# A change to a kernel

A Trainium2 kernel in raw Bass. Each change is traced through the code before it is run; then its result is given, and at the end why.

## The inputs

From the reference program:

~~~python
D_MODEL = 1024
BATCH = 1
SEQ = 512
DEPTH = 2
DEC_BATCH = 1
DEC_SEQ = 256
PAST_LEN = 128
N_META = 16
BLOCK = 128
WINDOW = 128
N_HEADS = 8
N_KV_HEADS = 2
GQA_GROUP = N_HEADS // N_KV_HEADS
HEAD_DIM = 64
Q_DIM = N_HEADS * HEAD_DIM
KV_DIM = N_KV_HEADS * HEAD_DIM
POOL_DIM = D_MODEL // 2
POOL_WINDOWS = (2, 4, 8, 16)
N_POOL_GROUPS = len(POOL_WINDOWS)
POOL_GROUP = POOL_DIM // N_POOL_GROUPS
IN_DIM = Q_DIM + 2 * KV_DIM + POOL_DIM
MIX_DIM = Q_DIM + POOL_DIM
N_FOURIER_GROUPS = 4
FOURIER_GROUP = D_MODEL // N_FOURIER_GROUPS
D_FF = 2816
N_EVEN = (DEPTH + 1) // 2
N_ODD = DEPTH // 2
EPS = 1e-6
NEG_INF = -1e30
kernel_name = "hybrid_bidir_swa_pool_fnet_encoder"
_drawn_inputs = setup_inputs
def setup_inputs(seed: int = 0) -> dict:
    key = jax.random.key(seed)
    ks = jax.random.split(key, 20)
    f32 = jnp.float32
    def nrm(k, shape, scale):
        return jax.random.normal(k, shape, f32) * scale
    def gain(k, shape):
        return 1.0 + 0.02 * jax.random.normal(k, shape, f32)
    return {
        "x_prompt": nrm(ks[0], (BATCH, SEQ, D_MODEL), 1.0),
        "x_sample": nrm(ks[1], (DEC_BATCH, DEC_SEQ, D_MODEL), 1.0),
        "meta_tokens": nrm(ks[2], (N_META, D_MODEL), 1.0),
        "norm_ffn1": gain(ks[3], (DEPTH, D_MODEL)),
        "ffn1_w_gate": nrm(ks[4], (DEPTH, D_MODEL, D_FF), D_MODEL ** -0.5),
        "ffn1_w_up": nrm(ks[5], (DEPTH, D_MODEL, D_FF), D_MODEL ** -0.5),
        "ffn1_w_down": nrm(ks[6], (DEPTH, D_FF, D_MODEL), D_FF ** -0.5),
        "norm_mix": gain(ks[7], (DEPTH, D_MODEL)),
        "w_in_ap": nrm(ks[8], (N_EVEN, D_MODEL, IN_DIM), D_MODEL ** -0.5),
        "attn_sink": nrm(ks[9], (N_EVEN, N_HEADS), 0.5),
        "pool_w": nrm(ks[10], (N_EVEN, N_POOL_GROUPS, POOL_GROUP, POOL_GROUP), POOL_GROUP ** -0.5),
        "pool_scale": gain(ks[11], (N_EVEN, POOL_DIM)),
        "w_out_ap": nrm(ks[12], (N_EVEN, MIX_DIM, D_MODEL), MIX_DIM ** -0.5),
        "w_out_fourier": nrm(ks[13], (N_ODD, D_MODEL, D_MODEL), D_MODEL ** -0.5),
        "norm_ffn2": gain(ks[14], (DEPTH, D_MODEL)),
        "ffn2_w_gate": nrm(ks[15], (DEPTH, D_MODEL, D_FF), D_MODEL ** -0.5),
        "ffn2_w_up": nrm(ks[16], (DEPTH, D_MODEL, D_FF), D_MODEL ** -0.5),
        "ffn2_w_down": nrm(ks[17], (DEPTH, D_FF, D_MODEL), D_FF ** -0.5),
        "norm_final": gain(ks[18], (D_MODEL,)),
    }
def setup_inputs(seed=0):
    import zlib
    import numpy as np
    out = dict(_drawn_inputs(seed))
    spreads = {}
    factors = {'norm_ffn1': 5.222,
     'norm_mix': 3.657,
     'attn_sink': 60.352,
     'pool_scale': 5.024,
     'norm_ffn2': 6.078,
     'norm_final': 8.391}
    for name, (base, spread) in spreads.items():
        noise = np.random.default_rng([zlib.crc32(name.encode()), seed]).standard_normal(out[name].shape)
        drawn = base * np.exp(spread * noise) if base else spread * noise
        out[name] = __import__('jax').numpy.asarray(drawn.astype(out[name].dtype))
    for name, factor in factors.items():
        out[name] = (out[name] * factor).astype(out[name].dtype)
    return out
~~~

## The kernel

This version passes the check below. Parts that the changes do not touch are left out, as marked.

~~~python
from contextlib import ExitStack
from dataclasses import dataclass
import numpy as np
import concourse.bass as bass
from concourse import mybir
from concourse.alu_op_type import AluOpType as ALU
P = 128
D_MODEL, D_FF, N_META = 1024, 2816, 16
L_PROMPT, L_SAMPLE = 512 + N_META, 256 + N_META
SEQS = ((0, L_PROMPT), (L_PROMPT, L_SAMPLE))
T = L_PROMPT + L_SAMPLE
TH = T // 2
KD = D_MODEL // P
KP = KD // 2
FF_TILES = D_FF // P
# ... lines 16 to 56 left out
NORMS = ("ffn1_0", "mix_0", "ffn2_0", "ffn1_1", "mix_1", "ffn2_1", "final")
NORM_FFN = {"ffn1_0": 0, "ffn2_0": 1, "ffn1_1": 2, "ffn2_1": 3}
N_FFN = 4
# ... lines 60 to 68 left out
CHUNK_AT = (0, 4, 8, 12, 16)
# ... lines 70 to 74 left out
FORM_OF = ("B11", "T1", "T2", "B22", "T3", "B21", "N4")
FORM_AT = {"B11": 0, "B21": 1, "B22": 2, "T1": 3, "T2": 4, "T3": 5, "N4": 6, "B12": 6}
# ... lines 77 to 79 left out
DOWN_ADDS = (("A", 0, 0), ("B", 1, 1), ("A", 0, 1), ("B", 0, 1), ("A", 1, 1), ("C", 0, 0), ("A", 1, 0))
ACT_FORMS = ("B11", "T1", "T2", "B22", "B21", "N4")
ACT_SUMS = ("T1", "T3", "T2", "N4")
TAKEN_BY = {"B11": "T1", "T2": "T2", "B22": "T2", "B21": "N4"}
# ... lines 84 to 90 stand in the diff
NS = 6
SUM_AHEAD, HI_AHEAD, LO_AHEAD = 5, 4, 3
# ... lines 93 to 119 left out
GU = [[0] * FF_TILES for _ in range(N_FFN)]
DS = [[[0] * GROUPS for _ in range(PLAIN_CHUNK)] for _ in range(N_FFN)]
DN = [[0] * (2 * KD if f == ENDING[0] else KD) for f in range(N_FFN)]
WIN, WOUT, WF = [], [], []
# ... lines 124 to 142 left out
def plan_strassen(what):
    of = {name: plan_load((*what, name), QUARTER) for name in ("A21", "A11", "A22", "A12")}
    first = len(W_UNITS)
# ... lines 146 to 151 left out
    for name, kind in (("A11", "S3"), ("A21", "S3"), ("A22", "S1"), ("A12", "S4")):
        LAST_SUM[of[name]] = SUM_AT[first + WEIGHT_OF.index(kind)]
    return first
def parts_of(n):
    return (3, n - 3)
# ... lines 157 to 163 stand in the diff
            else:
                GU[f][j] = plan_strassen(("gate_up", f, j))
            if c and j == CHUNK_AT[c]:
# ... lines 167 to 203 left out
    LO_AT.append(_n)
TILES = ((0, 2, 4, 6, 1, 3, 5, 7),) + (tuple(range(KD)),) * (N_FFN - 1)
# ... lines 206 to 222 stand in the diff
    return N_ACT * f + len(ACT_FORMS) * N_PAIRS + t + 1
def act_sum_at(f, c, k, name):
    return len(ACT_SUMS) * (N_PAIRS * f + 2 * c + k) + ACT_SUMS.index(name) + 1
def down_at(f, c, g):
    return N_DOWN * f + GROUPS * c + g
# ... lines 228 to 233 stand in the diff
    odd = (j - CHUNK_AT[c]) % 2 == 1
    return False, not odd, odd
# ... lines 236 to 242 stand in the diff
        _n += 2 if _j + 1 == FF_TILES else 1
        SCALED_AT.append(_n)
def build(nc, x, gains, sinks, ident_in, alibi_in, alibi_end_in, sink_end_in, edges_in, pool_w_in,
# ... lines 246 to 259 left out
    def as32(ap):
        return ap.bitcast(f32)
# ... lines 262 to 264 left out
    gain = sb("gain", [P, len(NORMS) * KD + 4])
# ... lines 266 to 269 left out
    rstd = sb("rstd", [P, T])
# ... lines 271 to 273 left out
    (w_lo, xf_hi, xf_lo, act_hi, act_lo, g0, g1, up, p5) = scope([
        ("w_lo", [P, NS, QUARTER], f32r),
        ("xf_hi", [P, 7, KP, TH], f32r), ("xf_lo", [P, 7, KP, TH], f32r),
        ("act_hi", [P, 7, 2, TH], f32r), ("act_lo", [P, 7, 2, TH], f32r),
        ("g0", [P, T], f32), ("g1", [P, T], f32), ("up", [P, T], f32), ("p5", [P, TH], f32)])
    gate = (g0, g1)
    (w_sum, _, xf32, _, act32, square_g, sum_sq_g) = scope([
        ("w_sum", [P, NS, QUARTER], f32),
        ("xfh32", [P, 7, KP, TH], f32), ("xf32", [P, 7, KP, TH], f32),
        ("acth32", [P, 7, 2, TH], f32), ("act32", [P, 7, 2, TH], f32),
        ("square_g", [P, T], f32), ("sum_sq_g", [P, T], f32)])
# ... lines 285 to 343 left out
    def two(ap):
        return ap.rearrange("p (b t) -> p b t", b=2)
# ... lines 346 to 358 left out
    unit_done = sem("unit_done")
# ... lines 360 to 373 left out
    down_added = sem("down_added")
    in_evac = sem("in_evac")
    out_added = sem("out_added")
    four_added = sem("four_added")
    t1_gained = sem("t1_gained")
    form_added = sem("form_added")
    form_hi = sem("form_hi")
    form_ready = sem("form_ready")
# ... lines 382 to 384 left out
    sum_done = sem("sum_done")
# ... lines 386 to 391 left out
    rstd_done = sem("rstd_done")
# ... lines 393 to 398 left out
    y_out = sem("y_out")
    block = ctx.enter_context(nc.Block())
# ... lines 401 to 406 stand in the diff
    def plain_of(i):
        return (xn_hi, xn_lo) if i == NORMS.index("mix_0") else (fx_hi, fx_lo)
    BCAST_NORMS = [0, 1, 2, 3, 5, 6]
# ... lines 410 to 413 left out
        at = LOADS[u.of[u.kind]].at + u.at
        return raw[:, at:at + u.cols]
    def quarter(u, name):
        at = LOADS[u.of[name]].at
        return raw[:, at:at + QUARTER]
    def table(r, cols, rows=P):
        at = LOADS[TABLES[r]].at
# ... lines 421 to 473 left out
        for half, (t0, t1) in enumerate(END_TOKENS):
# ... lines 475 to 530 left out
    def _(pool):
# ... lines 532 to 550 left out
        def low_parts(a, b):
            for n in range(a, b):
                if n in LOW_AT:
                    u = W_UNITS[n]
                    pool.wait_ge(negative_done, NEGATIVE_AT[n])
# ... lines 556 to 562 stand in the diff
        network(0, "ffn1_0")
        pool.wait_ge(unit_done, WIN[0])
# ... lines 565 to 637 left out
    def _(act):
        A = nc.scalar
# ... lines 640 to 656 left out
        def weights_to(k, limit=N_UNITS):
            while made[0] < N_UNITS and HI_ORDER[made[0]] < limit and due(HI_ORDER[made[0]]) <= k + HI_AHEAD:
                weight_hi(HI_ORDER[made[0]])
                made[0] += 1
        def table_part(r):
# ... lines 662 to 666 left out
            else:
# ... lines 668 to 670 left out
                A.activation(cs_hi[0:rows, a:b], table(r, b - a, rows), ACT.Copy).then_inc(table_hi, 1)
        def squares(i, n, m):
            square, sum_sq = sums_of(i, n)
            if n == 0:
                if i:
# ... lines 676 to 682 stand in the diff
        def plain_hi(i, m):
            A.activation(plain_of(i)[0][:, m, :], h[:, m, :], ACT.Copy,
                         scale=gain[:, i * KD + m:i * KD + m + 1]).then_inc(xn_hi_done, 1)
        def block_high(f, m):
            i, k = norm_of_ffn(f), m // 2
            for half, c, t, n in token_parts(f):
                name = (("B11", "B12"), ("B21", "B22"))[m % 2][half]
                last = A.activation(xf_hi[:, FORM_AT[name], k, c:c + n], h[:, m, t:t + n], ACT.Copy,
                                    scale=gain[:, i * KD + m:i * KD + m + 1])
            last.then_inc(form_hi, 1)
        def t1_gain(f):
            i, C, at = norm_of_ffn(f), FFN_COLS[f], FORM_AT["T1"]
            act.wait_ge(form_added, added_at(f, "T1"))
            for k in range(KP):
                last = A.activation(xf32[:, at, k, 0:C], xf32[:, at, k, 0:C], ACT.Copy,
                                    scale=gain[:, i * KD + 2 * k:i * KD + 2 * k + 1])
            last.then_inc(t1_gained, 1)
# ... lines 700 to 710 stand in the diff
            A.activation(xf_hi[:, at, :, 0:C], source[:, :, 0:C], ACT.Copy).then_inc(form_hi, 1)
# ... lines 712 to 728 stand in the diff
            A.activation(g[:, 0:W], g[:, 0:W], ACT.Silu).then_inc(silu_done, 1)
        def act_high(J):
            f, j = divmod(J, FF_TILES)
            t, W = j - CHUNK_AT[PLAIN_CHUNK], 2 * FFN_COLS[f]
            act.wait_ge(prod_done, J + 1)
            A.activation(plain_hi_act[:, t, 0:W], plain_act[:, t, 0:W], ACT.Copy).then_inc(act_hi_done, 1)
        def act_form_high(J, name):
            f, j = divmod(J, FF_TILES)
            c = CHUNK_OF[j]
            k, C, at, source = (j - CHUNK_AT[c]) // 2, FFN_COLS[f], ACT_AT[name], ACT32_AT[name]
            if name in ("B11", "B21"):
                act.wait_ge(prod_done, J + 1)
            else:
                act.wait_ge(act_summed, act_sum_at(f, c, k, "T3" if name == "B22" else name))
            n = 2 if name == "B22" else 1
            A.activation(act_hi[:, at:at + n, k, 0:C], act32[:, source:source + n, k, 0:C], ACT.Copy)\
# ... lines 745 to 787 stand in the diff
            if m == 0:
                act.wait_ge(stat_done, i)
            elif m > 1:
                act.wait_ge(sum_done, 7 * i + 6 * half + m - 1)
# ... lines 792 to 802 left out
                weights_to(n + 1)
            end_square(D, 2 * KD - 1)
# ... lines 805 to 813 stand in the diff
                    last, after_down = j == FF_TILES - 1, t == 1 and c > 0
                    plain, even, odd = kind_of(j - 1)
                    weights_to(n0)
                    act.wait_ge(unit_done, n0 + 1)
# ... lines 818 to 824 stand in the diff
                    if S:
                        act.wait_ge(up2_done, S)
                    A.activation(p5[:, 0:C], banks[:, SUM53, 0:C], ACT.Copy).then_inc(copied, 1)
                    weights_to(n0 + 2)
                    act.wait_ge(unit_done, n0 + 3)
# ... lines 830 to 832 left out
                    if even:
                        act_form_high(J - 1, "B11")
                    weights_to(n0 + 3)
# ... lines 836 to 841 stand in the diff
                    if last:
                        act.wait_ge(scaled, SCALED_AT[J] - 1)
                        A.activation(g[:, C:W], g[:, C:W], ACT.Silu)
# ... lines 845 to 945 left out
        for at in range((NQ - 2) // 2, len(ATT_TILES)):
# ... lines 947 to 955 left out
            norm_tile(norm_of("ffn2_0"), m)
# ... lines 957 to 990 left out
    def _(dve):
        V = nc.vector
# ... lines 993 to 1000 left out
                ins = V.tensor_tensor(out, quarter(u, "A21"), quarter(u, "A22"), ALU.add)
# ... lines 1002 to 1008 left out
                ins = V.tensor_tensor(out, quarter(u, "A21"), quarter(u, "A11"), ALU.subtract)
# ... lines 1010 to 1016 left out
        def weights_to(k, limit=N_UNITS):
            while made[0] <= min(k + LO_AHEAD, limit - 1):
                while summed[0] <= min(made[0] - LO_AHEAD + SUM_AHEAD, limit - 1):
                    if W_UNITS[summed[0]].kind[0] == "S":
                        weight_sum(summed[0])
                    summed[0] += 1
                if made[0] not in LOW_AT:
                    weight_lo(made[0])
                made[0] += 1
# ... lines 1026 to 1035 left out
        def add_square(i, n):
            square, sum_sq = sums_of(i, n)
            if n:
                dve.wait_ge(sq_done, i * KD + n + 1)
                if n > 1:
                    dve.wait_ge(sum_done, 7 * i + n - 1)
                V.tensor_tensor(sum_sq[:, :], sum_sq[:, :], square[:, :], ALU.add).then_inc(sum_done, 1)
# ... lines 1043 to 1046 left out
        def block_low(f, m):
            i, k = norm_of_ffn(f), m // 2
            dve.wait_ge(form_hi, block_at(f, m))
            for half, c, t, n in token_parts(f):
                at = FORM_AT[(("B11", "B12"), ("B21", "B22"))[m % 2][half]]
                last = V.scalar_tensor_tensor(xf_lo[:, at, k, c:c + n], h[:, m, t:t + n],
                                              gain[:, i * KD + m:i * KD + m + 1],
                                              as32(xf_hi[:, at, k, c:c + n]), ALU.mult, ALU.subtract)
            last.then_inc(form_ready, 1)
        def t1_sum(f):
            first = FFN_TOKENS[f][0][0][0]
            for half, c, t, n in token_parts(f):
                if half:
                    last = V.tensor_tensor(xf32[:, FORM_AT["T1"], :, c:c + n], h[:, 0:KD:2, t:t + n],
                                           h[:, 0:KD:2, first + c:first + c + n], ALU.subtract)
# ... lines 1062 to 1068 stand in the diff
                    if half:
                        last = V.scalar_tensor_tensor(xf32[:, FORM_AT["T2"], k, c:c + n],
                                                      h[:, 2 * k + 1, t:t + n], gain[:, g:g + 1],
# ... lines 1072 to 1074 left out
        def less_t2(f, name):
# ... lines 1076 to 1080 left out
            for k in range(KP):
                m = 2 * k + (1 if name == "N4" else 0)
                out = n4[:, k, 0:C] if name == "N4" else xf32[:, FORM_AT[name], k, 0:C]
                last = V.scalar_tensor_tensor(out, h[:, m, t:t + C], gain[:, i * KD + m:i * KD + m + 1],
                                              xf32[:, FORM_AT["T2"], k, 0:C], ALU.mult, ALU.subtract)
            last.then_inc(form_added, 1)
        def form_low(f, name):
            C, at = FFN_COLS[f], FORM_AT[name]
            dve.wait_ge(form_hi, sum_form_at(f, name))
# ... lines 1090 to 1113 stand in the diff
                for s, (rows, at) in enumerate(FT):
                    c = slice(0, 5) if s == 0 else slice(5, 8)
                    last = V.tensor_scalar(var[0:rows, c], banks[0:rows, STAT, c], 1.0 / D_MODEL,
                                           EPS, ALU.mult, ALU.add)
            else:
                last = V.tensor_scalar(var[0:100, :], banks[0:100, STAT, 0:KD], 1.0 / D_MODEL, EPS,
                                       ALU.mult, ALU.add)
            last.then_inc(var_done, 1)
        def diagonal(i):
            dve.wait_ge(rstd_tok_done, i + 1)
            dve.wait_ge(const_in, 32)
            V.tensor_tensor(diag[0:100, :].rearrange("p (k t) -> p k t", k=KD),
                            ident[0:100, None, 0:100].to_broadcast([100, KD, 100]),
                            rstd_tok[0:100, :, None].to_broadcast([100, KD, 100]),
                            ALU.mult).then_inc(diag_done, 1)
        def spread(i):
            b = BCAST_NORMS.index(i) + 1
            dve.wait_ge(bcast_done, b)
            cols = FFN_COLS[NORM_FFN[NORMS[i]]] if NORMS[i] in NORM_FFN else TH
            V.tensor_copy(two(rstd[:, 0:2 * cols]), banks[:, AUX:AUX + 2, 0:cols])\
                .then_inc(rstd_done, 1)
            dve.wait_ge(rstd_done, b)
# ... lines 1136 to 1148 left out
        def ffn(f, norm_before, norm_after):
# ... lines 1150 to 1155 left out
            def up_second(J):
                S = strassen_before(J)
# ... lines 1158 to 1160 left out
                V.tensor_tensor(up[:, C:W], up[:, C:W], r2, ALU.mult).then_inc(up2_scaled, 1)
            def scale_gate(j, S):
                dve.wait_ge(g1_done, S)
                dve.wait_ge(g2_done, S)
                V.tensor_tensor(gate[j % 2][:, 0:W], gate[j % 2][:, 0:W], rstd[:, 0:W], ALU.mult).then_inc(scaled, 1)
# ... lines 1166 to 1180 stand in the diff
            def act_sum(j, J, name):
                c = CHUNK_OF[j]
                k = (j - CHUNK_AT[c]) // 2
# ... lines 1184 to 1194 left out
            def act_form_low(j, name):
# ... lines 1196 to 1210 left out
            def down_adds(c, g, q):
                d, (name, row, half) = down_at(f, c, g), DOWN_ADDS[q]
                for mu in range(2):
# ... lines 1214 to 1224 left out
                    for _, c0, t, n in parts:
                        last = V.scalar_tensor_tensor(h[:, m, t:t + n], banks[:, bank, c0:c0 + n], 0.5,
                                                      h[:, m, t:t + n], ALU.mult, ALU.add)
                    last.then_inc(strassen_added, 1)
            def plain_gate(j, J):
                base, n = plain_bank(j), GU[f][j]
                kinds = LEAD_OF[j]
                dve.wait_ge(unit_done, n + kinds.index("A12") + 1)
                V.tensor_tensor(two(gate[j % 2][:, 0:W]), banks[:, base:base + 2, 0:C], two(rstd[:, 0:W]),
                                ALU.mult).then_inc(scaled, 1)
                dve.wait_ge(unit_done, n + kinds.index("A22") + 1)
                V.tensor_tensor(two(up[:, 0:W]), banks[:, base + 2:base + 4, 0:C], two(rstd[:, 0:W]),
# ... lines 1237 to 1294 stand in the diff
                for part, c, t, n in token_parts(f):
                    if part == half:
                        last = V.scalar_tensor_tensor(h[:, m, t:t + n], banks[:, 4 + step % 4, c:c + n], 0.5,
                                                      h[:, m, t:t + n], ALU.mult, ALU.add)
                last.then_inc(down_added, 1)
# ... lines 1300 to 1326 left out
            def ending():
# ... lines 1328 to 1339 left out
                end_add(2 * KD - 1)
                end_variance(1)
# ... lines 1342 to 1375 stand in the diff
                    if even:
# ... lines 1377 to 1383 stand in the diff
                    if even:
                        act_form_low(j - 1, "B11")
                    if odd:
# ... lines 1387 to 1392 stand in the diff
                        up_second(J)
                    if odd:
# ... lines 1395 to 1400 stand in the diff
                        dve.wait_ge(g1_done, S + 1)
                        V.tensor_tensor(g[:, 0:C], g[:, 0:C], r1, ALU.mult).then_inc(scaled, 1)
# ... lines 1403 to 1433 left out
            for m in range(KD):
                n = DN[f][m]
                weights_to(n, limit)
                if m:
                    dve.wait_ge(unit_done, DN[f][m - 1] + 2)
                    add_to_h(f, m - 1).then_inc(down_added, 1)
                    norm_tile(norm_after, m - 1)
                weights_to(n + 1, limit)
            n = DN[f][KD - 1] + 2
            if f == 2:
# ... lines 1444 to 1453 stand in the diff
            norm_tile(0, m)
            if n in (1, 5):
# ... lines 1456 to 1550 left out
        for at in range((NQ - 4) // 2, len(ATT_TILES)):
            tile_lo(at)
        for g in range(4):
            dve.wait_ge(mix_hi_done, len(ATT_TILES) + g + 1)
            V.tensor_tensor(mx_lo[:, 4 + g, :], u_pad[:, g, 0:T], as32(mx_hi[:, 4 + g, :]), ALU.subtract)\
                .then_inc(mix_ready, 1)
        for m in range(KD):
# ... lines 1558 to 1567 stand in the diff
        table_part(2)
        cd = pd = 0
# ... lines 1570 to 1591 left out
        for m in range(KD):
            even, odd = banks[:, 4 + 2 * (m % 2), :], banks[:, 5 + 2 * (m % 2), :]
# ... lines 1594 to 1617 left out
    def _(pe):
# ... lines 1619 to 1640 left out
        def square_block(n, bank, x_hi, x_lo, before=None):
# ... lines 1642 to 1650 left out
        def statistics(i):
            pe.wait_ge(sum_done, 7 * i + 7)
            pe.wait_ge(setup_done, 2)
            tiles = [(100 * k, 100) for k in range(KD)]
            if i == norm_of("mix_1"):
                tiles = [(t0, rows) for t0, rows, _ in FT_TILES]
            for k, (t0, rows) in enumerate(tiles):
                ins = M.matmul(banks[0:rows, STAT, k:k + 1], sums_of(i, 0)[1][:, t0:t0 + rows], ones[:, 0:1],
                               start=True, stop=True)
            ins.then_inc(stat_done, 1)
        def broadcast(i):
            pe.wait_ge(diag_done, BCAST_NORMS.index(i) + 1)
            halves = FFN_TOKENS[NORM_FFN.get(NORMS[i], 1)]
            for half, bank_runs in enumerate(halves):
                c = 0
                for t, n in bank_runs:
                    ins = M.matmul(banks[:, AUX + half, c:c + n], ones[0:100, :],
                                   diag[0:100, t:t + n], start=True, stop=True)
                    c += n
            ins.then_inc(bcast_done, 1)
        def ffn(f, norm_before):
            C = FFN_COLS[f]
            def product(j, q):
                n, J, name = GU[f][j] + q, f * FF_TILES + j, PRODUCTS[q]
                S = strassen_before(J)
                weights_ready(n)
                if q == 0 and j > 1 and j - 1 in CHUNK_AT:
                    pe.wait_ge(strassen_added, added_down(down_at(f, CHUNK_OF[j], 0) - 1, PRODUCTS.index("P2"), 1))
                if name == "P1":
                    bank = j % 2
# ... lines 1681 to 1691 stand in the diff
                    pe.wait_ge(copied, 4 * S + 2)
# ... lines 1693 to 1704 stand in the diff
                    M.matmul(out, a_hi, b_lo, start=False, stop=False, skip_group_check=True)
                    ins = M.matmul(out, a_lo, b_hi, start=False, stop=k == KP - 1, skip_group_check=True)
                ins.then_inc(unit_done, 1)
            def plain_unit(j, u):
# ... lines 1709 to 1739 left out
            def down_group(c, g):
                d, n0 = down_at(f, c, g), DS[f][c][g]
                J = f * FF_TILES + CHUNK_AT[c + 1] + 1
                S = strassen_before(J)
# ... lines 1744 to 1773 left out
            def ending(c):
                D = f * KD
                for step, n0 in enumerate(DN[f]):
# ... lines 1777 to 1782 left out
                    for part, n_part in enumerate(parts_of(CHUNKS[c])):
# ... lines 1784 to 1791 left out
                        ins.then_inc(unit_done, 1)
                    if step == KD:
                        end_statistics(0)
                    if step == KD + 2:
# ... lines 1796 to 1818 stand in the diff
            if f == ENDING[0]:
                ending(PLAIN_CHUNK)
# ... lines 1821 to 1939 left out
        for at in range(len(ATT_TILES) - 2, len(ATT_TILES)):
# ... lines 1941 to 2077 left out
        lead = w.shape[:-2]
# ... lines 2079 to 2138 left out
~~~

## The check

Each version is built for the chip and then run in the instruction-level simulator with its race detector on. The run must end, and the outputs must be finite and agree with the reference within bounds. A version can fail by a data race, a semaphore race, a deadlock, NaN or inf, wrong values, a read of memory that it has not written, or a refusal by the build. The simulator fills memory that was never written with NaN and refuses most reads of bytes that still belong to an earlier tile. The race detector takes semaphore waits and drains, with what follows from them, as order. Queue order serves between TensorE's matmuls and transposes, except in the row-tile case below; on another engine it does not order a compute instruction's write after an earlier compute instruction's read, whatever the distance. It also counts as data races, when nothing orders them, two engines on one PSUM bank and 32-partition quadrant, reads included; two matmuls from different row tiles of one tiling mode into one bank and quadrant; and two Pool instructions in which different Q7 cores both read or both write the same 16 partitions, the cores being counted from each operand's start partition. A wait on an engine's compute instruction covers its earlier compute instructions. Most reads of SBUF or PSUM bytes last written under another tensor's name are refused, padding included.

## Change 1, to the kernel above

~~~diff
--- before.py
+++ after.py
@@ -84,7 +84,7 @@
 N_PAIRS = CHUNK_AT[PLAIN_CHUNK] // 2
 N_ACT = len(ACT_FORMS) * N_PAIRS + CMAX
 N_DOWN = GROUPS * PLAIN_CHUNK
-LEAD = 2
+LEADS = (2, 0, 0, 2)
 LEAD_OF = (("A11", "A21", "A12", "A22"), ("A11", "A12", "A21", "A22"))
 QUARTER = KP * P
 QUARTER_AT = {"A11": 0, "A21": QUARTER, "A12": 2 * QUARTER, "A22": 3 * QUARTER}
@@ -157,7 +157,7 @@
 def plan_ffn(f):
     for c, n in enumerate(CHUNKS):
         for j in range(CHUNK_AT[c], CHUNK_AT[c] + n):
-            if j < LEAD:
+            if j < LEADS[f]:
                 GU[f][j] = len(W_UNITS)
                 for name in LEAD_OF[j]:
                     plan_raw(("gate_up", f, j, name), QUARTER, name)
@@ -206,17 +206,24 @@
 EARLY = (1, 2)
 WARM_UP = 20
 SUMS = ("T1", "T2", "T3", "N4")
-N_FORM = KD + len(SUMS)
+PAIR_FORMS = {"B11": 1, "T1": 2, "B21": 3, "B22": 3, "T2": 4, "T3": 4, "N4": 4}
+ADD_ORDER = ("T1", "T2", "N4", "T3")
+FORMS_BEFORE = [sum(4 * KP if g in EARLY else KD + len(SUMS) for g in range(f)) for f in range(N_FFN + 1)]
+ADDED_BEFORE = [sum(4 * KP if g in EARLY else len(SUMS) for g in range(f)) for f in range(N_FFN + 1)]
+GAINED_BEFORE = [sum(KP if g in EARLY else 1 for g in range(f)) for f in range(N_FFN + 1)]
 def block_at(f, m):
-    return N_FORM * f + TILES[f].index(m) + 1
+    return FORMS_BEFORE[f] + TILES[f].index(m) + 1
 def sum_form_at(f, name):
-    return N_FORM * f + KD + SUMS.index(name) + 1
+    return FORMS_BEFORE[f] + KD + SUMS.index(name) + 1
+def pair_form_at(f, k, name):
+    return FORMS_BEFORE[f] + 4 * k + PAIR_FORMS[name]
 def added_at(f, name):
-    order = SUMS if f in EARLY else ("T1", "T2", "N4", "T3")
-    return len(SUMS) * f + order.index(name) + 1
+    return ADDED_BEFORE[f] + ADD_ORDER.index(name) + 1
+def pair_added_at(f, k, name):
+    return ADDED_BEFORE[f] + 4 * k + SUMS.index(name) + 1
 def strassen_before(J):
     f, j = divmod(J, FF_TILES)
-    return f * (FF_TILES - LEAD) + max(0, j - LEAD)
+    return sum(FF_TILES - LEADS[g] for g in range(f)) + max(0, j - LEADS[f])
 def act_at(f, c, k, name):
     return N_ACT * f + len(ACT_FORMS) * (2 * c + k) + ACT_FORMS.index(name) + 1
 def plain_act_at(f, t):
@@ -228,6 +235,8 @@
 def added_down(d, q, mu):
     return 2 * len(DOWN_ADDS) * d + 2 * q + mu + 1
 def kind_of(j):
+    if j < 0:
+        return False, False, False
     c = CHUNK_OF[j]
     if c == PLAIN_CHUNK:
         return True, False, False
@@ -236,7 +245,7 @@
 def down_bank(d, name, mu):
     return {"A": 4 + 2 * (d % 2), "B": 2, "C": 0}[name] + mu
 def plain_bank(j):
-    return 4 * ((LEAD - j) % 2)
+    return 4 * (j % 2)
 SCALED_AT, _n = [], 0
 for _f in range(N_FFN):
     for _j in range(FF_TILES):
@@ -401,6 +410,8 @@
     def norm_of(stage):
         return NORMS.index(stage)
     def sums_of(i, n):
+        if NORM_FFN.get(NORMS[i]) in EARLY:
+            return up, rstd
         return (squares_x[n % 3], sum_sq_x) if NORMS[i] in NORM_FFN else (square_g, sum_sq_g)
     def norm_of_ffn(f):
         return NORMS.index(("ffn1_0", "ffn2_0", "ffn1_1", "ffn2_1")[f])
@@ -556,7 +567,7 @@
                     pool.dma_start(w_lo[:, n % NS, 0:u.cols], source(LOADS[u.of[u.kind]].what),
                                    accum_op=ALU.add).then_inc(low_made[n % NS], 16)
         def network(f, name):
-            first = GU[f][0] + (6 if f in EARLY else 8)
+            first = GU[f][0] + 8
             low_parts(GU[f][0], first)
             power(norm_of(name))
             low_parts(first, DN[f][0])
@@ -676,7 +687,7 @@
                     act.wait_ge(stat_done, i)
                 A.activation(sum_sq[:, :], h[:, m, :], ACT.Square).then_inc(sq_done, 1)
             else:
-                ahead = 3 if NORMS[i] in NORM_FFN else 1
+                ahead = 3 if NORMS[i] in NORM_FFN and NORM_FFN[NORMS[i]] not in EARLY else 1
                 if n > ahead:
                     act.wait_ge(sum_done, 7 * i + n - ahead)
                 A.activation(square[:, :], h[:, m, :], ACT.Square).then_inc(sq_done, 1)
@@ -700,11 +711,11 @@
         def form_high(f, name):
             C, at = FFN_COLS[f], FORM_AT[name]
             if name == "T1":
-                act.wait_ge(t1_gained, f + 1)
+                act.wait_ge(t1_gained, GAINED_BEFORE[f] + 1)
             else:
                 act.wait_ge(form_added, added_at(f, name))
             if name == "N4":
-                act.wait_ge(unit_done, GU[f][LEAD - 1] + LEAD_OF[LEAD - 1].index("A21") + 1)
+                act.wait_ge(unit_done, GU[f][1] + LEAD_OF[1].index("A21") + 1)
                 source = n4
             else:
                 source = xf32[:, at, :, :]
@@ -712,17 +723,34 @@
         def norm_tile(i, m):
             if NORMS[i] in NORM_FFN:
                 f = NORM_FFN[NORMS[i]]
-                block_high(f, m)
                 if f in EARLY:
+                    pair_high(f, m)
                     squares(i, m, m)
+                else:
+                    block_high(f, m)
             else:
                 if i != norm_of("final"):
                     plain_hi(i, m)
                 squares(i, m, m)
+        def pair_high(f, m):
+            k, odd = divmod(m, 2)
+            g = gain[:, norm_of_ffn(f) * KD + m:norm_of_ffn(f) * KD + m + 1]
+            t2 = xf32[:, FORM_AT["T2"], k, :]
+            if odd:
+                A.activation(xf_hi[:, FORM_AT["B21"]:FORM_AT["B22"] + 1, k, :], two(h[:, m, :]), ACT.Copy, scale=g)\
+                    .then_inc(form_hi, 1)
+                act.wait_ge(form_added, pair_added_at(f, k, "N4"))
+                A.activation(xf_hi[:, FORM_AT["T2"]:FORM_AT["N4"] + 1, k, :],
+                             xf32[:, FORM_AT["T2"]:FORM_AT["N4"] + 1, k, :], ACT.Copy).then_inc(form_hi, 1)
+            else:
+                A.activation(xf_hi[:, FORM_AT["B11"], k, :], h[:, m, 0:TH], ACT.Copy, scale=g).then_inc(form_hi, 1)
+                act.wait_ge(form_added, pair_added_at(f, k, "T1"))
+                A.activation(t2, t2, ACT.Copy, scale=g).then_inc(t1_gained, 1)
+                act.wait_ge(t1_gained, GAINED_BEFORE[f] + k + 1)
+                A.activation(xf_hi[:, FORM_AT["T1"], k, :], t2, ACT.Copy).then_inc(form_hi, 1)
         def late_squares(f, n0, n1):
-            if f not in EARLY:
-                for n in range(n0, n1):
-                    squares(norm_of_ffn(f), n, TILES[f][n])
+            for n in range(n0, n1):
+                squares(norm_of_ffn(f), n, TILES[f][n])
         def silu(J):
             W, g = 2 * FFN_COLS[J // FF_TILES], gate[J % FF_TILES % 2]
             act.wait_ge(scaled, SCALED_AT[J])
@@ -745,43 +773,24 @@
                 .then_inc(act_hi_done, 1)
         def lead(f):
             n0, n1, J = GU[f][0], GU[f][1], f * FF_TILES
-            early = f in EARLY
             weights_to(n0)
-            if early:
-                t1_gain(f)
-                weights_to(n0 + 1)
-                form_high(f, "T1")
-                weights_to(n0 + 2)
-                form_high(f, "T2")
-                weights_to(n0 + 3)
-                form_high(f, "T3")
-            else:
-                late_squares(f, 0, 4)
-                weights_to(n0 + 1)
-                late_squares(f, 4, KD)
-                t1_gain(f)
-                weights_to(n0 + 2)
-                form_high(f, "T1")
-                weights_to(n0 + 3)
-                form_high(f, "T2")
+            late_squares(f, 0, 4)
+            weights_to(n0 + 1)
+            late_squares(f, 4, KD)
+            t1_gain(f)
+            weights_to(n0 + 2)
+            form_high(f, "T1")
+            weights_to(n0 + 3)
+            form_high(f, "T2")
             weights_to(n1)
-            if early:
-                silu(J)
             weights_to(n1 + 1)
-            if early:
-                act_form_high(J, "B11")
-            else:
-                silu(J)
+            silu(J)
             weights_to(n1 + 2)
-            if early:
-                act_form_high(J, "T1")
-            else:
-                form_high(f, "T3")
-                act_form_high(J, "B11")
+            form_high(f, "T3")
+            act_form_high(J, "B11")
             weights_to(n1 + 3)
             form_high(f, "N4")
-            if not early:
-                act_form_high(J, "T1")
+            act_form_high(J, "T1")
         def end_square(D, step):
             i, (half, m) = norm_of("final"), divmod(step, KD)
             act.wait_ge(down_added, D + step + 1)
@@ -805,9 +814,10 @@
         def ffn(f, norm_after):
             C = FFN_COLS[f]
             W = 2 * C
-            lead(f)
+            if f not in EARLY:
+                lead(f)
             for c, n_tiles in enumerate(CHUNKS):
-                for j in range(max(LEAD, CHUNK_AT[c]), CHUNK_AT[c] + n_tiles):
+                for j in range(max(LEADS[f], CHUNK_AT[c]), CHUNK_AT[c] + n_tiles):
                     n0, J, t = GU[f][j], f * FF_TILES + j, j - CHUNK_AT[c]
                     S = strassen_before(J)
                     g, acc = gate[j % 2], j % 2
@@ -818,7 +828,7 @@
                     if J >= 2:
                         act.wait_ge(prod_done, J - 1)
                     A.activation(g[:, 0:C], banks[:, acc, 0:C], ACT.Copy).then_inc(copied, 1)
-                    if not after_down:
+                    if j and not after_down:
                         silu(J - 1)
                     weights_to(n0 + 1)
                     act.wait_ge(unit_done, n0 + 2)
@@ -836,6 +846,8 @@
                     weights_to(n0 + 4)
                     act.wait_ge(unit_done, n0 + 5)
                     act.wait_ge(prod_done, J)
+                    if j == 0:
+                        act.wait_ge(sum_done, 7 * norm_of_ffn(f) + 7)
                     A.activation(up[:, C:W], banks[:, acc, 0:C], ACT.Copy).then_inc(copied, 1)
                     if even:
                         act_form_high(J - 1, "T1")
@@ -1062,7 +1074,7 @@
             last.then_inc(form_added, 1)
         def t2_sum(f):
             i = norm_of_ffn(f)
-            dve.wait_ge(t1_gained, f + 1)
+            dve.wait_ge(t1_gained, GAINED_BEFORE[f] + 1)
             for k in range(KP):
                 g = i * KD + 2 * k + 1
                 for half, c, t, n in token_parts(f):
@@ -1090,24 +1102,57 @@
             if name == "T1":
                 dve.wait_ge(form_added, added_at(f, "T2"))
             elif name == "T2":
-                dve.wait_ge(form_added, len(SUMS) * (f + 1))
+                dve.wait_ge(form_added, ADDED_BEFORE[f + 1])
             source = n4 if name == "N4" else xf32[:, at, :, :]
             V.tensor_tensor(xf_lo[:, at, :, 0:C], source[:, :, 0:C], as32(xf_hi[:, at, :, 0:C]),
                             ALU.subtract).then_inc(form_ready, 1)
         def norm_tile(i, m):
             if NORMS[i] in NORM_FFN:
                 f = NORM_FFN[NORMS[i]]
-                block_low(f, m)
                 if f in EARLY:
-                    add_square(i, m)
+                    pair_low(f, m)
+                else:
+                    block_low(f, m)
             else:
                 if i != norm_of("final"):
                     plain_lo(i, m)
                 add_square(i, m)
+        def pair_low(f, m):
+            i, (k, odd) = norm_of_ffn(f), divmod(m, 2)
+            g = gain[:, i * KD + m:i * KD + m + 1]
+            t1, t2 = FORM_AT["T1"], xf32[:, FORM_AT["T2"], k, :]
+            if odd:
+                dve.wait_ge(t1_gained, GAINED_BEFORE[f] + k + 1)
+                dve.wait_ge(form_ready, pair_form_at(f, k, "T1"))
+                V.scalar_tensor_tensor(t2, h[:, m, TH:T], g, t2, ALU.mult, ALU.subtract).then_inc(form_added, 1)
+                dve.wait_ge(form_added, pair_added_at(f, k, "T2"))
+                for name, tile in (("T3", m - 1), ("N4", m)):
+                    V.scalar_tensor_tensor(xf32[:, FORM_AT[name], k, :], h[:, tile, 0:TH],
+                                           gain[:, i * KD + tile:i * KD + tile + 1], t2,
+                                           ALU.mult, ALU.subtract).then_inc(form_added, 1)
+                dve.wait_ge(form_hi, pair_form_at(f, k, "B22"))
+                at = slice(FORM_AT["B21"], FORM_AT["B22"] + 1)
+                V.scalar_tensor_tensor(xf_lo[:, at, k, :], two(h[:, m, :]), g, as32(xf_hi[:, at, k, :]),
+                                       ALU.mult, ALU.subtract).then_inc(form_ready, 1)
+                dve.wait_ge(form_hi, pair_form_at(f, k, "N4"))
+                at = slice(FORM_AT["T2"], FORM_AT["N4"] + 1)
+                V.tensor_tensor(xf_lo[:, at, k, :], xf32[:, at, k, :], as32(xf_hi[:, at, k, :]),
+                                ALU.subtract).then_inc(form_ready, 1)
+                add_square(i, m - 1)
+            else:
+                V.tensor_tensor(t2, h[:, m, TH:T], h[:, m, 0:TH], ALU.subtract).then_inc(form_added, 1)
+                if m:
+                    add_square(i, m - 1)
+                dve.wait_ge(form_hi, pair_form_at(f, k, "B11"))
+                V.scalar_tensor_tensor(xf_lo[:, FORM_AT["B11"], k, :], h[:, m, 0:TH], g,
+                                       as32(xf_hi[:, FORM_AT["B11"], k, :]), ALU.mult, ALU.subtract)\
+                    .then_inc(form_ready, 1)
+                dve.wait_ge(form_hi, pair_form_at(f, k, "T1"))
+                V.tensor_tensor(xf_lo[:, t1, k, :], t2, as32(xf_hi[:, t1, k, :]), ALU.subtract)\
+                    .then_inc(form_ready, 1)
         def late_squares(f, n0, n1):
-            if f not in EARLY:
-                for n in range(n0, n1):
-                    add_square(norm_of_ffn(f), n)
+            for n in range(n0, n1):
+                add_square(norm_of_ffn(f), n)
         def variance(i):
             dve.wait_ge(stat_done, i + 1)
             if i == norm_of("mix_1"):
@@ -1166,15 +1211,15 @@
             def product(j, J):
                 dve.wait_ge(silu_done, J + 1)
                 dve.wait_ge(up1_done, J + 1)
-                if j >= LEAD:
+                if j >= LEADS[f]:
                     dve.wait_ge(up2_scaled, strassen_before(J) + 1)
                 c = CHUNK_OF[j]
                 t = j - CHUNK_AT[c]
                 if c == PLAIN_CHUNK:
                     out, a, b = plain_act[:, t, 0:W], up[:, 0:W], gate[j % 2][:, 0:W]
                 else:
-                    if j == LEAD:
-                        dve.wait_ge(form_ready, N_FORM * (f + 1))
+                    if j == LEADS[f] and f not in EARLY:
+                        dve.wait_ge(form_ready, FORMS_BEFORE[f + 1])
                     at = slice(ACT32_AT["B21"], ACT32_AT["B22"] + 1, 2) if t % 2 else slice(0, ACT32_AT["B12"] + 1, 6)
                     out, a, b = act32[:, at, t // 2, 0:C], two(up[:, 0:W]), two(gate[j % 2][:, 0:W])
                 V.tensor_tensor(out, a, b, ALU.mult).then_inc(prod_done, 1)
@@ -1237,58 +1282,30 @@
                                 ALU.mult).then_inc(up1_done, 1)
             def lead():
                 n0, n1, J = GU[f][0], GU[f][1], f * FF_TILES
-                early = f in EARLY
                 weights_to(n0)
-                if early:
-                    t1_sum(f)
-                    weights_to(n0 + 1)
-                    t2_sum(f)
-                    variance(norm_before)
-                    weights_to(n0 + 2)
-                    diagonal(norm_before)
-                    form_low(f, "T1")
-                    weights_to(n0 + 3)
-                    less_t2(f, "T3")
-                    spread(norm_before)
-                else:
-                    late_squares(f, 0, 3)
-                    t1_sum(f)
-                    late_squares(f, 3, 6)
-                    weights_to(n0 + 1)
-                    late_squares(f, 6, KD)
-                    weights_to(n0 + 2)
-                    variance(norm_before)
-                    t2_sum(f)
-                    weights_to(n0 + 3)
-                    diagonal(norm_before)
-                    form_low(f, "T1")
+                late_squares(f, 0, 3)
+                t1_sum(f)
+                late_squares(f, 3, 6)
+                weights_to(n0 + 1)
+                late_squares(f, 6, KD)
+                weights_to(n0 + 2)
+                variance(norm_before)
+                t2_sum(f)
+                weights_to(n0 + 3)
+                diagonal(norm_before)
+                form_low(f, "T1")
                 weights_to(n1)
-                if early:
-                    plain_gate(0, J)
-                else:
-                    less_t2(f, "N4")
+                less_t2(f, "N4")
                 weights_to(n1 + 1)
-                if early:
-                    less_t2(f, "N4")
-                    product(0, J)
-                else:
-                    spread(norm_before)
-                    plain_gate(0, J)
+                spread(norm_before)
+                plain_gate(0, J)
                 weights_to(n1 + 2)
-                if early:
-                    act_sum(0, J, "T1")
-                    form_low(f, "T2")
-                    act_form_low(0, "B11")
-                else:
-                    less_t2(f, "T3")
-                    product(0, J)
-                    act_sum(0, J, "T1")
+                less_t2(f, "T3")
+                product(0, J)
+                act_sum(0, J, "T1")
                 weights_to(n1 + 3)
-                if early:
-                    form_low(f, "T3")
-                else:
-                    form_low(f, "T2")
-                    act_form_low(0, "B11")
+                form_low(f, "T2")
+                act_form_low(0, "B11")
             def end_add(step):
                 i, (half, m) = norm_of("final"), divmod(step, KD)
                 dve.wait_ge(unit_done, DN[ENDING[0]][step] + 2)
@@ -1342,34 +1359,39 @@
                 end_diagonal(1)
                 for m in range(KD):
                     end_scale(1, m)
-            lead()
+            early = f in EARLY
+            if not early:
+                lead()
             for c, n_tiles in enumerate(CHUNKS):
-                for j in range(max(LEAD, CHUNK_AT[c]), CHUNK_AT[c] + n_tiles):
+                for j in range(max(LEADS[f], CHUNK_AT[c]), CHUNK_AT[c] + n_tiles):
                     n0, J, t = GU[f][j], f * FF_TILES + j, j - CHUNK_AT[c]
                     S = strassen_before(J)
                     g = gate[j % 2]
                     last, after_down = j == FF_TILES - 1, t == 1 and c > 0
                     late = c < PLAIN_CHUNK and t == 3
                     plain, even, odd = kind_of(j - 1)
-                    if j == LEAD:
+                    if j == 1:
+                        spread(norm_before)
+                    if j and j == LEADS[f]:
                         plain_gate(j - 1, J - 1)
                     elif after_down:
                         down_adds(c - 1, GROUPS - 1, len(PRODUCTS) - 1)
-                    else:
+                    elif j:
                         up_first(j - 1, J - 1)
                         scale_gate(j - 1, S)
                     weights_to(n0)
                     if late:
                         act_form_low(j - 2, "B21")
-                    if j > LEAD and not after_down:
+                    if j > LEADS[f] and not after_down:
                         up_second(J - 1)
-                    if j == LEAD:
+                    if j and j == LEADS[f]:
                         act_form_low(j - 2, "T1")
-                        form_low(f, "N4" if f in EARLY else "T3")
+                        form_low(f, "T3")
                     weights_to(n0 + 1)
                     if late:
                         act_form_low(j - 2, "N4")
-                    product(j - 1, J - 1)
+                    if j:
+                        product(j - 1, J - 1)
                     weights_to(n0 + 2)
                     if plain:
                         act_low(j - 1, J - 1)
@@ -1377,7 +1399,7 @@
                         act_sum(j - 1, J - 1, "T1")
                     weights_to(n0 + 3)
                     dve.wait_ge(unit_done, n0 + 4)
-                    if j == LEAD and f not in EARLY:
+                    if j and j == LEADS[f]:
                         form_low(f, "N4")
                     dve.wait_ge(copied, 4 * S + 3)
                     V.tensor_tensor(g[:, C:W], banks[:, SUM53, 0:C], g[:, C:W], ALU.add).then_inc(g2_done, 1)
@@ -1387,6 +1409,8 @@
                         act_sum(j - 1, J - 1, "T3")
                         act_sum(j - 1, J - 1, "T2")
                     weights_to(n0 + 4)
+                    if j == 0:
+                        variance(norm_before)
                     if last:
                         dve.wait_ge(g2_done, S + 1)
                         V.tensor_tensor(g[:, C:W], g[:, C:W], r2, ALU.mult).then_inc(scaled, 1)
@@ -1395,6 +1419,8 @@
                         act_form_low(j - 1, "T2")
                         act_sum(j - 1, J - 1, "N4")
                     weights_to(n0 + 5)
+                    if j == 0:
+                        diagonal(norm_before)
                     dve.wait_ge(unit_done, n0 + 6)
                     V.tensor_tensor(g[:, 0:C], banks[:, OWN2, 0:C], g[:, 0:C], ALU.add).then_inc(g1_done, 1)
                     if last:
@@ -1444,10 +1470,13 @@
                 table_part(0)
             dve.wait_ge(unit_done, n)
             add_to_h(f, KD - 1).then_inc(down_added, 1)
-            if f != 2:
+            if f == 0:
                 weights_to(n)
             norm_tile(norm_after, KD - 1)
-            if f != 1:
+            if f == 1:
+                weights_to(n)
+                add_square(norm_after, KD - 1)
+            else:
                 variance(norm_after)
         dve.wait_ge(gain_in, 16)
         for n, m in enumerate(TILES[0]):
@@ -1558,10 +1587,13 @@
             dve.wait_ge(unit_done, WOUT[m] + 2)
             V.tensor_tensor(two(h[:, m, :]), slot(2 + m % 2), two(h[:, m, :]), ALU.add)\
                 .then_inc(out_added, 1)
-            weights_to(WOUT[m] + 2)
+            if m < KD - 1:
+                weights_to(WOUT[m] + 2)
             norm_tile(norm_of("ffn2_0"), m)
             if m < KD - 1:
                 weights_to(WOUT[m] + 3)
+        weights_to(GU[1][0])
+        add_square(norm_of("ffn2_0"), KD - 1)
         ffn(1, norm_of("ffn2_0"), norm_of("ffn1_1"))
         ffn(2, norm_of("ffn1_1"), norm_of("mix_1"))
         table_part(1)
@@ -1681,11 +1713,11 @@
                     pe.wait_ge(up1_done, J - 1)
                 elif name == "P5":
                     bank = SUM53
-                    if j > LEAD:
+                    if S:
                         pe.wait_ge(g2_done, S)
                 elif name == "P2":
                     bank = OWN2
-                    if j > LEAD:
+                    if S:
                         pe.wait_ge(g1_done, S)
                 elif name == "P3":
                     bank = SUM53
@@ -1693,12 +1725,14 @@
                 else:
                     bank = j % 2
                     pe.wait_ge(copied, 4 * S + {"P6": 1, "P7": 3, "P4": 4}[name])
-                if j == LEAD and FORM_OF[q] in SUMS:
+                if j and j == LEADS[f] and FORM_OF[q] in SUMS:
                     pe.wait_ge(form_ready, sum_form_at(f, FORM_OF[q]))
                 at = FORM_AT[FORM_OF[q]]
                 fresh = name in ("P1", "P5", "P2")
                 out = banks[:, bank, 0:C]
                 for k in range(KP):
+                    if j == 0:
+                        pe.wait_ge(form_ready, pair_form_at(f, k, FORM_OF[q]))
                     a_hi, a_lo = weights(n, k)
                     b_hi, b_lo = xf_hi[:, at, k, 0:C], xf_lo[:, at, k, 0:C]
                     M.matmul(out, a_hi, b_hi, start=fresh and k == 0, stop=False, skip_group_check=True)
@@ -1796,23 +1830,25 @@
                         end_broadcast(0)
                 end_statistics(1)
                 end_broadcast(1)
-            i, early = norm_before, f in EARLY
-            for u in range(4):
-                plain_unit(0, u)
-                if u == (1 if early else 3):
-                    statistics(i)
-            if early:
-                broadcast(i)
-            for u in range(4):
-                if u == 2:
-                    pe.wait_ge(rstd_done, BCAST_NORMS.index(i) + 1)
-                plain_unit(1, u)
-                if not early and u == 0:
-                    broadcast(i)
+            i = norm_before
+            if f not in EARLY:
+                for u in range(4):
+                    plain_unit(0, u)
+                statistics(i)
+                for u in range(4):
+                    if u == 2:
+                        pe.wait_ge(rstd_done, BCAST_NORMS.index(i) + 1)
+                    plain_unit(1, u)
+                    if u == 0:
+                        broadcast(i)
             for c, n_tiles in enumerate(CHUNKS):
-                for j in range(max(LEAD, CHUNK_AT[c]), CHUNK_AT[c] + n_tiles):
+                for j in range(max(LEADS[f], CHUNK_AT[c]), CHUNK_AT[c] + n_tiles):
                     for q in range(7):
                         product(j, q)
+                        if j == 0 and q == 3:
+                            statistics(i)
+                    if j == 0:
+                        broadcast(i)
                     if c and j == CHUNK_AT[c]:
                         for g in range(GROUPS):
                             down_group(c - 1, g)
~~~

### Trace

1. The diff, in order.
- `LEADS = (2, 0, 0, 2)`: FFNs 1 and 2 (EARLY) lose the plain lead; all 22 tiles are Strassen.
- Counters: `form_hi`/`form_ready`, `form_added` and `t1_gained` become prefix sums.
- `kind_of(-1)`, `plain_bank`.
- `sums_of`: squares go into `up`, sums into `rstd`.
- Pool: low parts over a range of eight units before `power`.
- ScalarE: `pair_high`, square lookahead of 1, lead reduced, j=0 guards, `sum_done` wait before the `up` copy.
- VectorE: `pair_low`, delayed `add_square`, `variance`/`diagonal` inside j=0, `spread` at j=1, moved `weights_to`.
- TensorE: per-k `form_ready` waits, `statistics` after q=3, `broadcast` after tile 0.

2. Totals. FORMS_BEFORE = 0, 12, 28, 44, 56. ADDED_BEFORE = 0, 4, 20, 36, 40. GAINED_BEFORE = 0, 1, 5, 9, 10. An early even tile increments `form_hi` at B11 and T1, an odd tile once for B21+B22 and once for T2..N4: 1, 2, 3, 4, as PAIR_FORMS says. `form_ready` in `pair_low` has the same four, in the same order. `form_added` gets T1, T2, T3, N4, which is SUMS order. `t1_gained` gets one per pair. FFN 0 keeps 8+4 forms and one gain. FFN 3 waits `t1_gained` for 10, reached by 1+4+4+1. The counts agree.

3. Algebra and shapes. Even: `t2 = h[m, TH:T] - h[m, 0:TH]`, then gained by the even tile's gain: T1. Odd: `g*h[m, TH:T] - t2` = B22 - T1 = T2. T3 = B11 - T2 and N4 = B21 - T2, the sources that `less_t2` takes (m even for T3, odd for N4). FORM_AT puts B21, B22 at 1, 2 and T2, T3, N4 at 4, 5, 6, so both slices are contiguous; `two(h[:, m, :])` is [P, 2, 400], like the destination. B12 shares slot 6 with N4, but no early code writes B12 and FORM_OF does not read it.

4. Is the T2 slot, now scratch for T1, overwritten too soon? Pair 0 of FFN 1: VectorE writes it (`form_added` 5). ScalarE waits 5, gains in place (`t1_gained` 2), waits 2, then copies to xf_hi T1 (`form_hi` 14). VectorE waits 14, writes xf_lo T1 (`form_ready` 14). In the odd tile it waits `form_ready` 14 before overwriting t2. Both readers are done. T3 and N4 wait `form_added` 6. ScalarE waits `form_added` 8 before reading slots 4..6, and VectorE waits `form_hi` 16 before rewriting those bytes as xf_lo; that wait also carries its own earlier reads, since ScalarE waited on 8. These values are read as xf32 and last written as xf32.

5. Can the tile handshake cycle? ScalarE does `pair_high(m)` and then `squares(m)`, which for m > 1 waits `sum_done` 7i+m-1, that is, add m-1. VectorE does add m-1 inside `pair_low(m)`: on even m after the T1 difference, on odd m at the end, having needed only `pair_high(m)`. m=2: add 1 needs squares 1, which has no sum wait. m=7: squares 7 needs add 6, at the end of `pair_low(7)`. Add 7 is explicit after the loop. Seven increments per norm, with no cycle.

6. Are `up` and `rstd` free? For FFN 2, `norm_tile` on VectorE follows `down_added`, and VectorE's last product and scaling precede that; ScalarE's visible squares depend on forms from the same VectorE stream (`form_added` wait in `pair_high(0)`), before the square into `rstd`. Squares into `up`: n=1 after that; n=2 waits add 1. ScalarE refills `up[:, C:W]` in tile 0 only after `sum_done` 7i+7. VectorE's `up_first(0)` runs in j=1, after `variance` waited `stat_done`, which TensorE raised after `sum_done` 7i+7. `spread` overwrites `rstd` after that chain too. For the mixing phase, the old users of `rstd` stand in omitted lines.

7. Does tile 0 scale with an unready rstd? At j=0 no printed scaling happens (`elif j`). At j=1 `spread` comes first, then `up_first(0)` and `scale_gate(0, S)`. For FFN 1, J=23 gives S=21, and `g1_done` 21 is tile 0's own. `strassen_before` starts at 20, 42, 64 for FFNs 1, 2, 3 (20+22+22). `product(0)` waits `up2_scaled` 21, and `up_second(0)` runs since 1 > 0. `silu` is skipped at j=0 and tile 0 gets it at j=1. The guard for the first T1 act form goes with j=LEADS; pair (0,1) now takes the same `even` and `odd` branches as pair (2,3).

8. Could statistics, power and broadcast wait in a ring? TensorE runs q=0..3, statistics (needs only add 7, before the tile on VectorE), then q=4..6 and broadcast. VectorE does `variance` after `weights_to(n0+4)` and `diagonal` after `weights_to(n0+5)`. Pool does its low parts among units 0..7 before `power`. Unit 7 reuses slot 1, freed by unit 1; its high part falls to ScalarE at `weights_to(n0+2)`, which depends only on units before the broadcast. VectorE's low part for unit n0+8 reuses a slot of unit n0+2. q=6 needs copies, and neither q=5 nor q=6 needs the diagonal. No ring appears.

9. PSUM. At FFN 2, P1 takes bank 0 and J=44 waits `up1_done` 43, which covers the plain tile J=42 reading banks 0..3; J=43 lies in 4..7. P5 and P2 wait `g2_done`/`g1_done` 42. The old wait on `rstd_done` guarded the second plain tile against the AUX banks. That tile is gone; the next printed writer of banks 4..7 is the chunk 0 down group, after act forms that follow `spread` on VectorE. STAT is read by `variance` before `diagonal`, hence before broadcast. The down banks of the plain chunk stand in omitted lines.

10. Moved weight work. Does ScalarE starve when VectorE postpones `weights_to(GU[1][0])`? VectorE's call at k makes lows to k+3 and sums to k+5. ScalarE at k+1 wants highs to k+5 for the units that need sums. So one call of lag is covered. In FFN 1 `weights_to(n)` still comes before add 7, and its needs (highs n+3, slot n-3) do not depend on add 7.

11. Does the new write range collide with mixing tensors? Slots 3..5 of xf_hi/xf_lo and `up` are now written while WOUT still runs; formerly the forms went to slots 0, 1, 2, 6. The mixing layout is in omitted lines. Sizes: mx_hi and mx_lo, at 8*800*4 B each, would total 51,200 B; act_hi, act_lo, g0 and g1 together are 51,200 B, with `up` after them. Such a layout would leave the new targets free, but it is not shown.

12. Operands. The new VectorE and ScalarE instructions touch SBUF only, full 128 partitions from partition 0. The statistics matmul takes `rstd`, [P, T], whose 800 columns are all written by squares. Nothing illegal is found.

13. Weighing. No printed line gives a fault. The riskiest new access is the overwrite of the shared T2 slot in `pair_low`, closed by the `form_hi` and `form_ready` T1 waits. What remains is the unseen overlay of the mixing scope. The forecast is a pass.

Verdict before the run: it passes the check (chance of passing: 77 in 100).

### Result

The version failed with a data race.

~~~text
RaceCondition: Single-core race (core 0)
READ(h) without proper synchronization with prior op WRITE(h) which is DVE instruction #1075, but this READ is only synchronized with DVE instructions through #1074.
Prior Instruction I-10412 : DVE TensorTensor wait:S[unit_done]>=242 out=[dt.float32@h_set:[[6400, 128], [1, 800]]] in=[dt.float32@banks_set+2048:[[4096, 128], [512, 2], [1, 400]], dt.float32@h_set:[[6400, 128], [1, 800]]] op=AluOpType.add  update:S[out_added]++1
Current Instruction I-10415 : DVE TensorTensor out=[dt.float32@xf32_set+6400:[[11200, 128], [1, 400]]] in=[dt.float32@h_set+400:[[6400, 128], [1, 400]], dt.float32@h_set:[[6400, 128], [1, 400]]] op=AluOpType.subtract  update:S[form_added]++1
~~~

## Trying a fix

Prior I-10412 is VectorE's `out_added` add, writing `h` tile 0 (DVE #1075). Current I-10415 is the T1 difference in `pair_low(1, 0)`: inputs `h_set+400` and `h_set`, output `xf32` offset 6400 = 4·4·400, slot T2, pair 0. It carries no wait, and its order reaches only #1074; VectorE's queue order does not count. `block_low` waited `form_hi` before reading `h`; the change's `pair_low` reads first. The odd tile slips too: `t1_gained` and `form_ready` T1 precede its new tile's conversion, yet T2 reads that tile. Each `h` tile's write must be ordered before its first read. Moving the existing B11 and B22 waits ahead of these reads restores `block_low`'s order for both FFNs, without new counts or left-out lines.

~~~diff
--- before.py
+++ after.py
@@ -1123,4 +1123,5 @@
             t1, t2 = FORM_AT["T1"], xf32[:, FORM_AT["T2"], k, :]
             if odd:
+                dve.wait_ge(form_hi, pair_form_at(f, k, "B22"))
                 dve.wait_ge(t1_gained, GAINED_BEFORE[f] + k + 1)
                 dve.wait_ge(form_ready, pair_form_at(f, k, "T1"))
@@ -1131,5 +1132,4 @@
                                            gain[:, i * KD + tile:i * KD + tile + 1], t2,
                                            ALU.mult, ALU.subtract).then_inc(form_added, 1)
-                dve.wait_ge(form_hi, pair_form_at(f, k, "B22"))
                 at = slice(FORM_AT["B21"], FORM_AT["B22"] + 1)
                 V.scalar_tensor_tensor(xf_lo[:, at, k, :], two(h[:, m, :]), g, as32(xf_hi[:, at, k, :]),
@@ -1141,8 +1141,8 @@
                 add_square(i, m - 1)
             else:
+                dve.wait_ge(form_hi, pair_form_at(f, k, "B11"))
                 V.tensor_tensor(t2, h[:, m, TH:T], h[:, m, 0:TH], ALU.subtract).then_inc(form_added, 1)
                 if m:
                     add_square(i, m - 1)
-                dve.wait_ge(form_hi, pair_form_at(f, k, "B11"))
                 V.scalar_tensor_tensor(xf_lo[:, FORM_AT["B11"], k, :], h[:, m, 0:TH], g,
                                        as32(xf_hi[:, FORM_AT["B11"], k, :]), ALU.mult, ALU.subtract)\
~~~

ScalarE converts B11 or B21 and B22 from the same `h` tile after its add, so `form_hi` carries that write to every first read. The new risk is a ring: ScalarE reaches B11 before waiting for T1 and B22 before N4, and its preceding square of tile m-1 needs only add m-2, already issued. Counts and space stay as they were. A second race under the left-out mixing layout or bank use remains possible, so a pass is likely, not sure. Chance of passing: 74 in 100.

The patched version passed the check.

The pass confirms the two moved waits together; neither was tested alone, and nothing was run on a chip. The patch cures the fault with more order than needed: T1 and T2 now wait for ScalarE's conversion. "without new counts or left-out lines" overstates: ScalarE's waits for the adds are left out. "needs only add m-2" fails at m=1: square 0 has `act.wait_ge(stat_done, i)`. A VectorE wait on the add's own semaphore, `out_added` for FFN 1 and `down_added` for FFN 2, before these reads would give the missing order directly.

## Why change 1 failed

The check states the rule: outside TensorE, only waits and drains, with what follows from them, count as order. Before the change the protection was indirect, through ScalarE's conversion of the same tile.

The Trainium skill's VectorE page says DRAIN does not make a same-engine read-after-write safe. Its cases are a [P,1] operand and a bf16 tail copy; this read differs, so harm on a chip is unclear.

The trace in hindsight. Step 5's answer holds: there is no cycle. But it followed `pair_low` only for cycles and never asked what the first read of `h` waits on. Step 4 examined t2 and the T3/N4 slots and left out the other operand, `h[:, m, TH:T]`, which VectorE itself had just written.

The printed lines were enough to raise the question: `V.tensor_tensor(two(h[:, m, :]), slot(2 + m % 2), ...)` increments `out_added`, and no printed wait for that add stands between it and the even branch's subtraction. The old `t1_sum` ran only after the `form_hi` waits of `block_low`. That ScalarE makes those forms after the add is likely, its wait being in omitted lines; the passes of the kernel before the change and of the patched version support it.

The false step that decides is 13: it said "No printed line gives a fault" and forecast a pass. It named the T2 overwrite as the riskiest access, which really is closed. Step 9 is false on a side point: J=42 and J=43 are not plain gate and up tiles in banks 0..3 and 4..7. They run `product` with q=0..6, whose P1 takes bank `j % 2`, here 0 and 1; the wait for `up1_done` 43 still covers J=42.

The recounted totals of steps 2, 4 and 11 hold.

To carry over. When a read on an engine other than TensorE is added, or moved ahead of a wait that used to precede it, check every operand that the same engine wrote. Between the write and the read there must be a drain, or a wait on the write's own semaphore, on a later compute instruction of that engine or on work ordered after the write, because the race detector does not take queue order there as enough.
